# A change to a kernel

A Trainium2 kernel in Tile. Each change is traced through the code before it is run; then its result is given, and at the end why.

## The inputs

From the reference program:

~~~python
D_MODEL = 1024
BATCH = 1
SEQ = 512
DEPTH = 1
CHUNK = 64
Q_BLOCK = 128
DA_HEADS = 4
DA_HEAD_DIM = 64
DA_WIDTH = DA_HEADS * 2 * DA_HEAD_DIM
SB_HEADS = 8
SB_HEAD_DIM = 64
SB_WIDTH = SB_HEADS * SB_HEAD_DIM
MIX_WIDTH = DA_WIDTH + SB_WIDTH
IN_WIDTH = 3 * DA_WIDTH + 3 * SB_WIDTH
REL_BUCKETS = 32
REL_MAX_DIST = 128
N_GROUPS = 4
EXPERTS_PER_GROUP = 8
N_EXPERTS = N_GROUPS * EXPERTS_PER_GROUP
TOP_K = 2
EXPERT_HIDDEN = 512
MOE_BLOCK = 256
EPS = 1e-6
CTX_LEN = 256
GRID_W = 64
FOURIER_GROUPS = 4
FOURIER_GROUP_DIM = 128
FOURIER_WIDTH = FOURIER_GROUPS * FOURIER_GROUP_DIM
MLA_HEADS = 8
QK_NOPE_DIM = 64
QK_ROPE_DIM = 32
V_HEAD_DIM = 64
Q_LORA_RANK = 256
KV_LORA_RANK = 128
MIX_WIDTH_2 = FOURIER_WIDTH + MLA_HEADS * V_HEAD_DIM
KV_COL = FOURIER_WIDTH + Q_LORA_RANK
IN_WIDTH_2 = FOURIER_WIDTH + Q_LORA_RANK + KV_LORA_RANK + QK_ROPE_DIM
D_FF = -(-8 * D_MODEL // (3 * 256)) * 256
ROPE_BASE = 10000.0
NORM_EPS = 1e-6
_drawn_inputs = setup_inputs
def setup_inputs(seed=0):
    out = dict(first_inputs(seed))
    for name, value in second_inputs(seed + 1).items():
        if name != "x":
            out[name + "_2"] = value
    return out
def setup_inputs(seed=0):
    import zlib
    import numpy as np
    out = dict(_drawn_inputs(seed))
    spreads = {}
    factors = {'qn_g': 2.677,
     'kn_g': 3.153,
     'lam_q1': 62.068,
     'sb_out_g': 2.824,
     'b_router_g': 53.608,
     'b_router_e': 6.544,
     'ctx_2': 3.155,
     'g_q_a_2': 8.0,
     'g_kv_a_2': 2.978,
     'lam_k2': 2.77,
     'subln_g': 4.071,
     'g_ffn': 2.86,
     'b_ada_2': 3.83,
     'g_post_mix_2': 4.877,
     'g_pre_ffn_2': 3.261,
     'g_post_ffn_2': 4.54}
    for name, (base, spread) in spreads.items():
        noise = np.random.default_rng([zlib.crc32(name.encode()), seed]).standard_normal(out[name].shape)
        drawn = base * np.exp(spread * noise) if base else spread * noise
        out[name] = __import__('jax').numpy.asarray(drawn.astype(out[name].dtype))
    for name, factor in factors.items():
        out[name] = (out[name] * factor).astype(out[name].dtype)
    return out
~~~

## The kernel

This version passes the check below. Parts that the changes do not touch are left out, as marked.

~~~python
import collections
import contextlib
import itertools
import math
import numpy as np
import concourse.bass as bass
from concourse import mybir
F32 = mybir.dt.float32
F32R = mybir.dt.float32r
BF16 = mybir.dt.bfloat16
I32 = mybir.dt.int32
AF = mybir.ActivationFunctionType
# ... lines 13 to 16 left out
P = 128
S = 512
D = 1024
NT = S // P
KD = D // P
EPS = 1e-6
NEG = -1e30
def constants():
# ... lines 25 to 31 left out
    tok = np.arange(S)
    f = np.float32(10000.0) ** (-np.arange(8, dtype=np.float32) / np.float32(8))
    ang = np.stack([(tok // 64)[:, None].astype(np.float32) * f, (tok % 64)[:, None].astype(np.float32) * f], 1)
    rope = np.stack([np.cos(ang), np.sin(ang)], 1)
    c["rope"] = np.ascontiguousarray(rope.reshape(NT, P, 32).transpose(1, 0, 2)).astype(np.float32)
    a = 2 * np.pi / S * (np.outer(np.arange(S), np.arange(256)) % S)
# ... lines 38 to 42 left out
    c["iota"] = np.arange(S, dtype=np.float32)[None, :]
# ... lines 44 to 57 left out
def packed(I):
    c = constants()
    f = lambda a: np.asarray(a).reshape(-1)
    rows = np.zeros((P, P), np.float32)
    r = 0
    for nm, k in ROWS:
        rows[r:r + k] = f(I[nm]).reshape(k, -1) if f(I[nm]).size == k * P else np.tile(f(I[nm]), 2)
        r += k
    sq = c.pop("sq")
    c["sq"] = np.concatenate([sq[:, :P], rows, sq[:, P:]], axis=1)
# ... lines 68 to 71 left out
    c["flat"] = np.concatenate([f(c.pop("iota")), f(I["b_router_g"]), f(I["b_router_e"])])[None]
# ... lines 73 to 75 left out
_INS = ['x', 'w_in', 'w_o', 'w1', 'w3', 'w2', 'ctx_2', 'w_ada_2', 'w_in_2', 'w_q_b_2', 'w_kv_b_2', 'w_fourier_2',
# ... lines 77 to 80 left out
class K:
    def __init__(self, tc, I, out, upto=9):
        self.tc, self.nc, self.I, self.out = tc, tc.nc, I, out
        self.n = 0
        self.upto = upto
        with (
            tc.tile_pool(name="const", bufs=1) as cp,
            tc.tile_pool(name="keep", bufs=1) as kp,
            tc.tile_pool(name="sm", bufs=4) as sm,
            tc.tile_pool(name="dram", bufs=1, space=DRAM) as dp,
        ):
            self.cp, self.kp, self.sm, self.dp = cp, kp, sm, dp
            pool = lambda nm, bufs=1: tc.tile_pool(name=nm, bufs=bufs, reuse_waits="tile")
            with tc.tile_pool(name="xgp", bufs=2) as self.xp, contextlib.ExitStack() as banks:
                banks.enter_context(self.banks())
                with (pool("wsp", 3) as self.sp, tc.tile_pool(name="wst", bufs=NW) as self.wp,
                      tc.tile_pool(name="p1", bufs=1) as p1):
# ... lines 98 to 111 left out
    def banks(self):
        tc = self.tc
        with (
            tc.tile_pool(name=self.name("acc"), bufs=4, space=PSUM, reuse_waits="tile") as self.pa,
            tc.tile_pool(name=self.name("ps"), bufs=3, space=PSUM, reuse_waits="tile") as self.pq,
            tc.tile_pool(name=self.name("po"), bufs=1, space=PSUM, reuse_waits="tile") as self.po,
        ):
            yield
    def name(self, s):
        self.n += 1
        return f"{s}_{self.n}"
    def psum(self):
        t = self.pq.tile([P, 512], F32, tag="ps", name=self.name("ps"))
        return t
# ... lines 126 to 133 stand in the diff
        return tuple(self.kp.tile([P, 4, S], F32R, tag=f"{b}{i}", name=self.name(f"{b}{i}")) for b in ("hi", "lo"))
    def both(self):
        return self.picker([self.half(0), self.half(1)])
    @staticmethod
    def picker(hs):
        return lambda k, s=slice(None): tuple(b[:, k % 4, s] for b in hs[k // 4])
    def xg(self, dt=F32):
        return self.xp.tile([P, 4, 512], dt, tag="xg", name=self.name("xg"))
    def slot(self, dt=F32):
        return self.wp2.tile([P, 2048], dt, tag="w", name=self.name("w"))
    def expert(self, ws, tiles=None):
        out = []
        for i in range(2):
            out.append([])
# ... lines 148 to 159 stand in the diff
        return self.wp.tile([P, 4096], F32, tag="w", name=self.name("w"))
    def chunk(self, src):
        w = self.big()
        k, n = src.shape[1], src.shape[2]
        v = w[:, :k * n].rearrange("p (k n) -> p k n", k=k)
        self.nc.sync.dma_start(v, src)
        return v
    def split(self, src, gain=None, dst=None, eng=None):
        nc = self.nc
        m, n = src.shape
        if dst is None:
            dst = [self.sp.tile([P, 512], F32R, tag=f"w{b}", name=self.name(f"w{b}"))[:m, :n] for b in ("hi", "lo")]
        if gain is not None:
            self.split_to(*dst, src, gain)
            return dst
        hi, lo = dst
        nc.scalar.activation(hi, src, AF.Copy)
        (eng or nc.vector).tensor_tensor(lo, src, hi.bitcast(F32), ALU.subtract)
        return hi, lo
    def mm3(self, out, a, b, first, last):
# ... lines 180 to 182 left out
        mm(out, a[1], b[0], start=False, stop=last)
    def rsqrt(self, ss, scale, n):
        m = self.sm.tile([P, 16], F32, tag="rs_m", name=self.name("rs_m"))[:, :n]
        y = self.sm.tile([P, 16], F32, tag="rs_y", name=self.name("rs_y"))[:, :n]
        t = self.sm.tile([P, 16], F32, tag="rs_t", name=self.name("rs_t"))[:, :n]
# ... lines 188 to 190 left out
    def rsqrt1(self, scale, s0, s1=None):
        v = self.nc.vector
        m = self.sm.tile([P, 1], F32, tag="r1_m", name=self.name("r1_m"))
        y = self.sm.tile([P, 1], F32, tag="r1_y", name=self.name("r1_y"))
        t = self.sm.tile([P, 1], F32, tag="r1_t", name=self.name("r1_t"))
# ... lines 196 to 199 left out
    def newton(self, m, y, t):
        v = self.nc.vector
        v.tensor_scalar(y.bitcast(I32), m.bitcast(I32), -0.5, 1597463007.0 - 2.0 ** 22 - 2.0 ** 30, ALU.mult, ALU.add)
        for _ in range(3):
# ... lines 204 to 211 left out
        nc, I, cp = self.nc, self.I, self.cp
# ... lines 213 to 229 left out
        ps = self.psum()
# ... lines 231 to 239 left out
        nc, I, cp = self.nc, self.I, self.cp
# ... lines 241 to 254 left out
    def norm_rows(self, src, sq):
        nc = self.nc
        nt = src.shape[1]
        ss = self.sm.tile([P, 16], F32, tag="ss", name=self.name("ss"))
        for t in range(nt):
            nc.scalar.activation(sq[:, :D], src[:, t, :], AF.Square, accum_out=ss[:, t:t + 1])
        return self.rsqrt(ss[:, :nt], 1.0 / D, nt)
    def split_to(self, hi, lo, src, gain):
        nc = self.nc
        nc.scalar.activation(hi, src, AF.Identity, scale=gain)
        nc.vector.scalar_tensor_tensor(lo, src, gain, hi.bitcast(F32), ALU.mult, ALU.subtract)
    def phase1(self, p1):
        nc, I, tc = self.nc, self.I, self.tc
        v, sc, te, gp = nc.vector, nc.scalar, nc.tensor, nc.gpsimd
        T = lambda shape, nm, dt=F32, bufs=1: p1.tile(shape, dt, tag=nm, bufs=bufs, name=self.name(nm))
# ... lines 270 to 273 left out
        parts = [[self.xg(F32R) for _ in range(2)], [T([P, 4, S], nm, F32R) for nm in ("daq", "dak")]]
        gain = lambda k: self.cv("g_attn", k)
        def columns(t):
            for i in range(2):
# ... lines 278 to 280 left out
                hi, lo = (b[:, :, t * P:(t + 1) * P] for b in halves[i])
                pv = ps.rearrange("p (j q) -> p j q", j=4)
                sc.activation(hi, pv, AF.Copy)
                v.tensor_tensor(lo, pv, hi.bitcast(F32), ALU.subtract)
        columns(0)
        ac = [self.accum() for _ in range(NT)]
        for t in range(NT):
            s = slice(t * P, (t + 1) * P)
            for k in range(KD):
                wb = [b[k // 4][:, k % 4, :] for b in parts]
                if t == 0:
                    self.split(w[:, k, :], gain(k), wb)
# ... lines 293 to 295 left out
        ss = self.sm.tile([P, 16], F32, tag="ss", name=self.name("ss"))
        for t in range(NT):
            for i in range(2):
                sc.activation(T([P, S], "nsq", bufs=2), self.xin[:, t, i * S:(i + 1) * S], AF.Square,
# ... lines 300 to 304 left out
        for i, f in enumerate((0.125, -0.125)):
            v.tensor_scalar(rq[:, i, :], rx, f, None, ALU.mult)
        dav = [T([P, S], f"dav{t}") for t in range(NT)]
# ... lines 308 to 314 left out
        ps, ps2 = self.psum(), self.psum()
# ... lines 316 to 322 left out
        bias = T([P, 4, S], "bias")
        a = sk[:, :512]
        for i in range(4):
            nc.sync.dma_start(bias[32 * i:32 * i + 32],
                              bass.AP(a.tensor, a.offset + 127 - 32 * i, [[639, 32], [640 * 32, 4], [1, S]]))
# ... lines 328 to 340 left out
        rrow = T([P, S], "wt", bufs=3)
        ps = self.psum()
        for t in range(NT):
            te.matmul(ps[:, t * P:(t + 1) * P], rx[:, t:t + 1].to_broadcast([P, P]), self.ident, start=True, stop=True)
        sc.activation(rrow, ps, AF.Copy)
        halves = [slice(64 * a, 64 * a + 64) for a in range(2)]
        sbq = self.kp.tile([P, 4, 2, S], F32R, tag="x", name="sbq")
        sbk = [[T([P, S], f"sb{'qk'[a]}{j}", F32R) for a in range(2)] for j in range(4)]
        klo = self.xg(F32R)
        sbv = self.xg()
        sbv = [sbv[:, t, :] for t in range(NT)]
        daq = T([P, 4, S], "daq")
        dak = T([P, 4, S], "dak")
        def proj_cols(c, dst, lo, twice):
            w = self.chunk(win[:, :, c * 512:(c + 1) * 512])
            ac = [self.accum() for _ in range(4)]
            for k in range(KD):
                wh, wl = self.split(w[:, k, :], gain(k))
                for j in range(4):
                    s = slice(j * P, (j + 1) * P)
                    self.mm3(ac[j], (wh[:, s], wl[:, s]), hx(k), k == 0, k == KD - 1)
                yield
            for j in range(4):
                t = ac[j]
                if twice:
                    t = T([P, S], "g", bufs=3)
                    v.tensor_tensor(t, ac[j], rrow, ALU.mult)
                his = [b[r] for b, r in zip(dst[j], halves)]
                for r, hi in zip(halves, his):
                    sc.activation(hi, t[r], AF.Copy)
                for r, hi in zip(halves, his):
                    v.tensor_tensor(lo[j][r], t[r], hi.bitcast(F32), ALU.subtract)
                for a in range(2):
                    o = halves[1 - a]
                    gp.dma_start(dst[j][a][o], (dst[j][a] if twice else lo[j])[halves[a]])
        def proj_rows(c, done):
            w = self.chunk(win[:, :, c * 512:(c + 1) * 512])
            ac = [self.accum() for _ in range(4)]
            for k in range(KD):
                wb = self.split(w[:, k, :], gain(k))
                for t in range(NT):
                    s = slice(t * P, (t + 1) * P)
# ... lines 383 to 385 left out
                yield
# ... lines 387 to 453 left out
        def attention(kinds, fill):
            turns = [(f, t, j) for f in kinds for t in range(4) for j in range(4)]
            todo = collections.defaultdict(list)
# ... lines 457 to 511 left out
        def da_front(t, h):
# ... lines 513 to 530 left out
            if h == 0:
                nr.append(self.sm.tile([P, 4], F32, tag="nr", name=self.name("nr")))
# ... lines 533 to 556 left out
        def out_split(n):
# ... lines 558 to 562 left out
            for k in range(4):
                src = self.wo_raw[:, k, n * 512:n * 512 + 512]
                hi, lo = (b[:, k, :] for b in self.wos[n])
# ... lines 566 to 575 left out
        def gate():
# ... lines 577 to 582 left out
        nc, I = self.nc, self.I
        v, sc, te, gp = nc.vector, nc.scalar, nc.tensor, nc.gpsimd
# ... lines 585 to 595 left out
    def ada_chunk(self, T, cs, wa, c):
        nc, I = self.nc, self.I
        v, sc, te, gp = nc.vector, nc.scalar, nc.tensor, nc.gpsimd
        ba = self.cols[:, self.col["b_ada_2"]:self.col["b_ada_2"] + 48]
        w = self.chunk(wa[:, :, c * 512:(c + 1) * 512])
        ps = self.accum()
# ... lines 602 to 605 left out
        ev = self.hid()
        sc.activation(ev, ps, AF.Copy)
        cs = slice(c * 512, c * 512 + 512)
        for i in range(2 if c < 4 else 1):
            nc.scalar.dma_start(self.adr[:, i, cs], ev[i:97 + i:32, :])
    def ada_end(self, T):
        nc, kp = self.nc, self.kp
        v, te, gp = nc.vector, nc.tensor, nc.gpsimd
        ra = self.hid().rearrange("p (j c) -> p j c", j=4)[:64]
        for i, n in enumerate((48, 16)):
            gp.dma_start(ra[48 * i:48 * i + n], self.adr[:, i, :n * P].rearrange("j (b p) -> b j p", p=P))
        ps = self.psum()
        for j in range(4):
            te.matmul(ps[:, :64], ra[:, j, :], self.ident[:64, :64], start=j == 0, stop=j == 3)
        ba = self.cols[:, self.col["b_ada_2"]:self.col["b_ada_2"] + 48]
        v.tensor_tensor(self.mod[:, :48], ps[:, :48], ba, ALU.add)
        v.tensor_tensor(self.mod[:, 48:], ps[:, 48:64], ba[:, :16], ALU.add)
        gm = T([P, 16], "gmc")
        for i, nm in enumerate(("g_post_mix_2", "g_post_ffn_2")):
            g = self.cols[:, self.col[nm]:self.col[nm] + KD]
            v.tensor_tensor(gm[:, 8 * i:8 * i + 8], self.mod[:, 16 + 24 * i:24 + 24 * i], g, ALU.mult)
        ps = self.psum()
        te.transpose(ps[:16, :P], gm, self.ident)
        gr = T([16, P], "gmr")
        v.tensor_copy(gr, ps[:16, :P])
        self.gm = self.dp.tile([2, D], F32, name="gm")
        gp.dma_start(self.gm.rearrange("i (k p) -> (i k) p", p=P), gr)
        self.gain = kp.tile([P, 3, KD], F32, name="gain")
        for i, (nm, m) in enumerate((("g_pre_mix_2", 8), ("g_pre_ffn_2", 32), ("g_pre_mix_2", 56))):
            g = self.cols[:, self.col[nm]:self.col[nm] + KD]
            v.scalar_tensor_tensor(self.gain[:, i, :], self.mod[:, m:m + 8], 1.0, g, ALU.add, ALU.mult)
        self.shift = [self.mod[:, i:i + 8] for i in (0, 24, 48)]
    def modulated(self, src, which, dst, tmp):
        nc = self.nc
        v, sc, te, gp = nc.vector, nc.scalar, nc.tensor, nc.gpsimd
        nt = src.shape[1]
        n = nt * P
        for k in range(KD):
            ps = self.accum()
            for t in range(nt):
                te.transpose(ps[:, t * P:(t + 1) * P], src[:, t, k * P:(k + 1) * P], self.ident)
            h = tmp()
            hi, lo = dst(k)
            v.tensor_scalar(h[:, :n], ps[:, :n], self.gain[:, which, k:k + 1], self.shift[which][:, k:k + 1],
                            ALU.mult, ALU.add)
            sc.activation(hi, h[:, :n], AF.Copy)
            gp.tensor_tensor(lo, h[:, :n], hi.bitcast(F32), ALU.subtract)
            yield
    def latent(self, ps, rows, ss, gains, dst):
# ... lines 655 to 657 left out
        nc.vector.tensor_scalar(rows, ps, rs, None, ALU.mult)
        for i, (g, d) in enumerate(zip(gains, dst)):
            tp = self.accum()
            nc.tensor.transpose(tp[:, :P], rows[:, i * P:(i + 1) * P], self.ident)
            self.split_to(*d, tp[:, :P], g)
    def sumsq(self, ps, junk, ss=None):
        if ss is None:
            ss = self.sm.tile([P, 1], F32, tag="ss1", name=self.name("ss1"))
        self.nc.scalar.activation(junk, ps, AF.Square, accum_out=ss)
        return ss
    def context(self, junk, xv, w, tmp):
        nc = self.nc
        v, sc, te, gp = nc.vector, nc.scalar, nc.tensor, nc.gpsimd
# ... lines 671 to 674 left out
        hl = [self.slot(F32R).rearrange("p (k s) -> p k s", k=KD) for _ in range(2)]
        dst = lambda k: [b[:, k, :] for b in hl]
        yield
        yield from self.modulated(xv, 2, dst, tmp)
        ac = [self.accum() for _ in range(NC)]
        for k in range(KD):
            wb = self.split(w[:, k, :])
            for t in range(NC):
                s = slice(t * P, (t + 1) * P)
                self.mm3(ac[t][:, :160], [d[:, s] for d in dst(k)], wb, k == 0, k == KD - 1)
        yield
        for t in range(NC):
            s = slice(t * P, (t + 1) * P)
# ... lines 688 to 691 left out
            yield
    def router_operands(self):
        nc, I = self.nc, self.I
        v, gp = nc.vector, nc.gpsimd
        T = lambda shape, nm, dt=F32: self.cp.tile(shape, dt, name=self.name(nm))
        tt, ts = v.tensor_tensor, v.tensor_scalar
        E, CAP = 32, 64
        flat = T([P, S + 36], "flat")
        nc.sync.dma_start(flat, I["flat"].to_broadcast([P, S + 36]))
        iota, br = flat[:, :S], flat[:, S:]
# ... lines 702 to 712 left out
        ts(desc, iota[:, :8], -1.0, 8.0, ALU.mult, ALU.add)
        iota1 = T([P, CAP], "iota1")
        ts(iota1, iota[:, :CAP], 1.0, None, ALU.add)
        self.router = iota, iota1, desc, g2, wr, br, rt, tok1, small
    def phase2(self, p2):
        nc, I, tc = self.nc, self.I, self.tc
        v, sc, te, gp = nc.vector, nc.scalar, nc.tensor, nc.gpsimd
        T = lambda shape, nm, dt=F32, bufs=1: p2.tile(shape, dt, tag=nm, bufs=bufs, name=self.name(nm))
        tt, ts, stt = v.tensor_tensor, v.tensor_scalar, v.scalar_tensor_tensor
        E, CAP = 32, 64
        iota, iota1, desc, g2, wr, br, rt, tok1, _ = self.router
        load = {}
        def weights(i):
            if i < E // 2 and i not in load:
                load[i] = [self.expert([I[nm][0, 2 * i + a].rearrange("(p k) n -> p k n", p=P) for a in range(2)])
                           for nm in ("w1", "w3", "w2")]
# ... lines 729 to 732 left out
        Ab = T([P, NT, E], "Ab", BF16)
        rk = T([P, NT, E], "rk")
        st = T([P, NT, 84], "st")
        rs = T([P, NT, 4, 2, 9], "rs", F32R)
        def project(t, n):
            cs = slice(n * 512, n * 512 + 512)
            ac = self.accum()
# ... lines 740 to 744 left out
            junk = T([P, S], "pm")
            sc.activation(junk, x, AF.Square, accum_out=st[:, t, n:n + 1])
        def logits(t):
            xk = self.x[:, t, :].rearrange("q (p k) -> q k p", k=KD)
            ps = self.psum()
            for i in range(2):
# ... lines 751 to 753 left out
                hT = self.hid()
                sc.activation(hT, pt, AF.Copy)
                for k in range(4):
                    te.matmul(ps[:, :36], hT[:, k * P:(k + 1) * P], wr[:, 4 * i + k, :],
                              start=i + k == 0, stop=i + k == 4)
            return ps
        def route(t, ps, rstd):
            f = st[:, t, 4:]
            pos = iter(range(80))
            def new(n):
                i = next(pos)
                for _ in range(n - 1):
                    next(pos)
# ... lines 767 to 792 left out
            for u in range(t + 1):
                te.matmul(ps[:, 64:64 + E], self.tri if u == t else self.ones, Ab[:, u, :], start=u == 0, stop=u == t)
            stt(rk[:, t, :], ps[:, 64:64 + E], 1.0, Ab[:, t, :], ALU.add, ALU.mult)
# ... lines 796 to 808 left out
        def spread(t, rstd):
            if hs[t // 2] is None:
                hs[t // 2] = self.half(1 - t // 2)
            hi, lo = hv(t, 0), hv(t, 1)
            xk = self.x[:, t, :].rearrange("q (p k) -> q k p", k=KD)
            r = lambda b: b.rearrange("q (k p) -> q k p", k=KD)
            sc.activation(r(hi), xk, AF.Copy, scale=rstd)
            if t == 2:
                for h in (slice(0, KD // 2), slice(KD // 2, KD)):
                    xs = T([P, S], "pm").rearrange("q (k p) -> q k p", p=P)
                    gp.tensor_scalar(xs, xk[:, h], rstd, None, ALU.mult)
                    gp.tensor_tensor(r(lo)[:, h], xs, r(hi)[:, h].bitcast(F32), ALU.subtract)
            else:
                stt(r(lo), xk, rstd, r(hi).bitcast(F32), ALU.mult, ALU.subtract)
        def onehot(G, u, t):
            tt(G[:, t, :].rearrange("p (e s) -> p e s", e=4), iota1[:, None, :].to_broadcast([P, 4, CAP]),
               rk[:, t, u * 4:(u + 1) * 4, None].to_broadcast([P, 4, CAP]), ALU.is_equal)
        def gather(xg, G, ks):
            for k in ks:
                ps = self.psum()
                for i, (b, t) in enumerate((b, t) for t in range(NT) for b in range(2)):
                    te.matmul(ps[:, :2 * P], hv(t, b)[:, k * P:(k + 1) * P], G[:, t, :],
                              start=i == 0, stop=i == 2 * NT - 1)
                scaled(xg[:, k, :], ps[:, :2 * P], k)
        def scaled(dst, ps, k):
            if k % 2:
                sc.activation(dst, ps, AF.Copy, scale=g2[:, k:k + 1])
            else:
                ts(dst, ps, g2[:, k:k + 1], None, ALU.mult)
        def slots(G, u):
            ps = self.psum()
# ... lines 840 to 847 stand in the diff
            pv = ps[:, :36].rearrange("p (j b c) -> p j b c", j=2, b=2)
            cols = T([P, 2, 9], "slot_col")
            v.tensor_copy(cols, pv[:, :, 0, :])
            tt(cols, cols, pv[:, :, 1, :], ALU.add)
            cf = cols.rearrange("p j c -> p (j c)")
            gc = T([P, 2, 2], "gc", bufs=2)
            e = 4 * (u % 2)
# ... lines 855 to 861 stand in the diff
        for i, (t, n) in enumerate(((0, 0), (0, 1), (1, 0), (1, 1), (2, 1), (3, 1), (2, 0), (3, 0))):
            project(t, n)
            if i in (1, 3, 6, 7):
                rstd[t] = self.rsqrt1(1.0 / D, st[:, t, 0:1], st[:, t, 1:2])
                ps = logits(t)
                route(t, ps, rstd[t])
                onehot(G, 0, t)
        for t in range(NT):
            spread(t, rstd[t])
        def table():
            ps = self.psum()
            for t in range(NT):
# ... lines 874 to 886 stand in the diff
            tt(past, past, blk[:, 0, None, :].to_broadcast([P, NB, E]), ALU.mult)
            v.tensor_reduce(tab[:, :, 1], past, AX.X, ALU.add)
            tt(tab[:, :, 1], iota1[:, :NB], tab[:, :, 1], ALU.subtract)
            ts(tab[:, :, 1], tab[:, :, 1], float(CAP), None, ALU.mult)
            tabi = T([1, NB + 1], "tabi", I32)
            v.tensor_copy(tabi[:, :NB], tab[:1, :, 0])
            v.tensor_copy(tabi[:, NB:], blk[:1, 2, E - 1:])
            return tab, tabi
        NB, NX = 15, S // CAP - 1
        new_xg = lambda: self.xg().rearrange("p a (b s) -> p (a b) s", b=2)
        xg = new_xg()
        acs = [self.accum() for _ in range(4)] + [self.psum() for _ in range(3)]
        acs.append(self.po.tile([P, 512], F32, tag="o", name=self.name("o")))
        part = lambda k: acs[k][:, :2 * P]
        for t in range(NT):
            for k in range(KD):
                for b in range(2):
                    te.matmul(part(k), hv(t, b)[:, k * P:(k + 1) * P], G[:, t, :],
# ... lines 905 to 934 stand in the diff
            v.tensor_copy(cur, tab[:, bass.ds(ib, 1), :].rearrange("p o i -> p (o i)"))
# ... lines 936 to 942 stand in the diff
                tt(pk[:, t], rk[:, t, :].rearrange("p (g e) -> p g e", g=4), eq4, ALU.mult)
            v.tensor_reduce(rv[:, :, 0], pk.rearrange("p t g e -> p t (g e)"), AX.X, ALU.add)
            for t in range(NT):
                tt(pk[:, t], rt[:, t, :, :8], eq4, ALU.mult)
            v.tensor_reduce(rv[:, :, 1], pk.rearrange("p t g e -> p t (g e)"), AX.X, ALU.add)
            v.tensor_copy(rv[:, :, 2], tok1)
            ts(rv[:, :, 0], rv[:, :, 0], cur[:, 1:2], None, ALU.subtract)
            G = new_G()
            for t in range(NT):
                ts(G[:, t, :CAP], iota1, rv[:, t, 0:1], None, ALU.is_equal)
            ps = self.psum()
            for t in range(NT):
                te.matmul(ps[:CAP, :2], G[:, t, :CAP].bitcast(F32), rv[:, t, 1:], start=t == 0, stop=t == NT - 1)
            gc = T([P, 2, 2], "gc", bufs=2)
            v.tensor_copy(gc[:CAP, 0, :1], ps[:CAP, :1])
            ts(gc[:CAP, 1, :1], ps[:CAP, 1:2], -1.0, None, ALU.add)
            xg = new_xg()
            for k in range(KD):
                ps = self.psum()
                for i, (b, t) in enumerate((b, t) for t in range(NT) for b in range(2)):
                    te.matmul(ps[:, :CAP], hv(t, b)[:, k * P:(k + 1) * P], G[:, t, :CAP],
                              start=i == 0, stop=i == 2 * NT - 1)
# ... lines 965 to 971 stand in the diff
        w = [half(self.slot(), 416) for _ in range(2)]
        for i in range(2):
            self.nc.sync.dma_start(w[i], win[:, 4 * i:4 * i + 4, 512:928])
        ws = [[half(self.slot(F32R), 416) for _ in range(2)] for _ in range(2)]
        self.wl = lambda k: [b[k // 4][:, k % 4, :] for b in ws]
        self.free = [self.slot() for _ in range(6)]
        wu = [half(self.slot(), 512) for _ in range(2)]
        for i in range(2):
            self.nc.sync.dma_start(wu[i], win[:, 4 * i:4 * i + 4, :512])
        self.wu = lambda k: wu[k // 4][:, k % 4, :]
        def split_next():
            for k in range(KD):
# ... lines 984 to 1027 stand in the diff
        with contextlib.ExitStack() as again:
            with pool("mix") as self.pm:
                self.mix = [None, None]
                heads = pool("heads")
                self.ph = heads.__enter__()
                with pool("p3f") as p:
                    self.fourier(p, u)
                banks.close()
                with pool("p3b") as p:
                    self.attend2(p)
                heads.__exit__(None, None, None)
                again.enter_context(self.banks())
                with pool("p3c") as p:
                    y = p.tile([P, NT, D], F32, name="y_mix")
                    ready = self.mix_out(p, y)
                    halves = [self.half(0), self.half(1)]
                    tmp = lambda: p.tile([P, S], F32, tag="h", bufs=2, name=self.name("h"))
# ... lines 1045 to 1048 left out
    def pair(self, tag):
        t = self.pm.tile([P, 4096], F32R, tag=tag, name=self.name(tag))
        t = t.rearrange("p (b k s) -> p b k s", b=2, k=4)
        return t[:, 0], t[:, 1]
    def project2(self, p):
        nc, I = self.nc, self.I
        v, sc, te, gp = nc.vector, nc.scalar, nc.tensor, nc.gpsimd
        T = lambda shape, nm, dt=F32, bufs=1: p.tile(shape, dt, tag=nm, bufs=bufs, name=self.name(nm))
        tmp = lambda: T([P, S], "h", bufs=2)
        win = I["w_in_2"][0].rearrange("(k p) n -> p k n", p=P)
        rows, xn0, xn1, xc, wc, junk = self.free
        xn = [xn0, xn1]
        rows = rows[:, :NT * 416].rearrange("p (t n) -> p t n", t=NT)
# ... lines 1062 to 1069 left out
        lat = [self.xg(F32R).rearrange("p a s -> p (a s)") for _ in range(2)]
        self.qa = [b[:, :2 * S].rearrange("p (k s) -> p k s", k=2) for b in lat]
        self.kv = [b[:, 2 * S:2 * S + 768] for b in lat]
# ... lines 1073 to 1076 left out
        ac = [self.accum() for _ in range(NT)]
        later = []
        def finish(t):
            row = rows[:, t, :]
            sc.activation(row, ac[t][:, :416], AF.Copy)
            ss = self.sm.tile([P, 2], F32, tag="ssn", name=self.name("ssn"))
            cols = slice(0, 256), slice(256, 384)
            for i, c in enumerate(cols):
                sc.activation(T([P, 256], "sq")[:, :c.stop - c.start], row[:, c], AF.Square,
                              scale=(1.0 / 16, 2 ** -3.5)[i], accum_out=ss[:, i:i + 1])
            rs = self.rsqrt(ss, 1.0, 2)
            for i, c in enumerate(cols):
                v.tensor_scalar(row[:, c], row[:, c], rs[:, i:i + 1], None, ALU.mult)
            self.rotate(self.kr[:, 2 + t, None, :], row[:, None, 384:], t, T)
            def turn():
                s = slice(t * P, (t + 1) * P)
                ps = self.accum()
                for i in range(3):
                    te.transpose(ps[:, i * P:(i + 1) * P], row[:, i * P:(i + 1) * P], self.ident)
# ... lines 1096 to 1098 left out
            later.append(turn)
        for t in (0, 0, 1, 2, 3):
            next(nt[t])
        for t in range(NT):
            for k in range(KD):
                wb = self.wl(k)
                if k == 2 and t < NT - 1:
                    next(nt[t + 1])
                self.mm3(ac[t][:, :416], hx(k, slice(t * P, (t + 1) * P)), wb, k == 0, k == KD - 1)
            finish(t)
        ac = self.others()
        for k in range(KD):
            wh, wl = self.split(self.wu(k))
            for j in range(4):
                s = slice(j * P, (j + 1) * P)
# ... lines 1114 to 1116 left out
            for _ in range(3):
                next(context, None)
        for _ in context:
            pass
        u = self.half(1)
        for j in range(4):
            sc.activation(u[0][:, j, :], ac[j], AF.Copy)
            v.tensor_tensor(u[1][:, j, :], ac[j], u[0][:, j, :].bitcast(F32), ALU.subtract)
        return u
    def fourier(self, p, u):
        nc, I = self.nc, self.I
        v, sc, te, gp = nc.vector, nc.scalar, nc.tensor, nc.gpsimd
        T = lambda shape, nm, dt=F32, bufs=1: p.tile(shape, dt, tag=nm, bufs=bufs, name=self.name(nm))
        tmp = self.pm.tile([P, 4096], F32, tag="mix0", name=self.name("dft"))
# ... lines 1131 to 1140 left out
        heads = self.heads(0, kt, self.accum, tmp[:, 3328:], tmp[:, 2816:3328])
        for _ in range(4):
            next(heads)
        ab = [T([P, 4, 2, P], f"ab{b}", F32R) for b in range(2)]
        for i in range(2):
# ... lines 1146 to 1148 left out
            sc.activation(ab[0][:, :, i, :], pv, AF.Copy)
# ... lines 1150 to 1153 left out
        for t in range(NT):
            sc.activation(dh[0][:, t], dt[:, t], AF.Copy)
# ... lines 1156 to 1158 left out
        def first(g):
            ua = [b[:, g % 2] for b in um]
            for t in range(NT):
                ps = self.psum()
                s = slice(t * P, (t + 1) * P)
# ... lines 1164 to 1166 left out
                sc.activation(ua[0][:, t], pv, AF.Copy)
# ... lines 1168 to 1171 left out
        for g in range(4):
            cs = [self.accum() for _ in range(2)]
# ... lines 1174 to 1183 left out
            sc.activation(c1, cs[0][:, :258], AF.Copy)
            f = T([P, S], "f", bufs=1)
# ... lines 1186 to 1188 left out
            hi, lo = (b[:, g, :] for b in self.mix[0])
            sc.activation(hi, f, AF.Copy)
            gp.tensor_tensor(lo, f, hi.bitcast(F32), ALU.subtract)
            for _ in range(3):
                next(heads, None)
        for _ in heads:
            pass
    def heads(self, g, kt, bank, wqv, wkv):
        nc, I = self.nc, self.I
        v, sc, te, gp = nc.vector, nc.scalar, nc.tensor, nc.gpsimd
        T = lambda shape, nm, dt=F32, bufs=1: self.ph.tile(shape, dt, tag=nm, bufs=bufs, name=self.name(nm))
# ... lines 1200 to 1207 left out
        def columns(r, dst, s):
# ... lines 1209 to 1212 left out
            sc.activation(dst[0][:96, :, s], pv, AF.Copy)
            v.tensor_tensor(dst[1][:96, :, s], pv, dst[0][:96, :, s].bitcast(F32), ALU.subtract)
        wks = self.split(wkv)
        wqs = [self.split(wqv[:, k, :]) for k in range(2)]
        last = None
        for i in range(6 + NT):
            r = T([P, 4, 96], "rows", bufs=2)
            ps = bank()
            if i < 6:
                t, dst = i, kT
                s = slice(t * P, (t + 1) * P)
# ... lines 1224 to 1227 left out
            else:
                t, dst = i - 6, qT
                s = slice(t * P, (t + 1) * P)
# ... lines 1231 to 1234 left out
            sc.activation(r[:, :, :64], pv[:, :, :64], AF.Copy)
            if last:
                columns(*last)
            last = r, dst, s
            yield
        columns(*last)
    def rotate(self, dst, src, t, T):
        v = self.nc.vector
        nh = src.shape[1]
# ... lines 1244 to 1247 left out
        for i in range(2):
            v.tensor_tensor(m[2 * i], h(src, i), cos, ALU.mult)
            v.tensor_tensor(m[2 * i + 1], h(src, 1 - i), sin, ALU.mult)
        v.tensor_tensor(h(dst, 0), m[0], m[1], ALU.subtract)
        v.tensor_tensor(h(dst, 1), m[2], m[3], ALU.add)
    def attend2(self, p):
        nc, tc = self.nc, self.tc
        v, sc, te, gp = nc.vector, nc.scalar, nc.tensor, nc.gpsimd
        T = lambda shape, nm, dt=F32, bufs=1: p.tile(shape, dt, tag=nm, bufs=bufs, name=self.name(nm))
        scale = 96.0 ** -0.5
        self.mix[1] = self.pair("mix1")
        with (
            tc.tile_pool(name="ps_s", bufs=2, space=PSUM, reuse_waits="tile") as pss,
            tc.tile_pool(name="ps_t", bufs=3, space=PSUM, reuse_waits="tile") as pst,
            tc.tile_pool(name="ps_o", bufs=1, space=PSUM, reuse_waits="tile") as pso,
        ):
# ... lines 1264 to 1296 left out
            def end(g, t, o, sums):
# ... lines 1298 to 1300 left out
                def turn():
# ... lines 1302 to 1305 left out
                    hi, lo = (b[:, 2 * g:2 * g + 2, t * P:(t + 1) * P] for b in self.mix[1])
# ... lines 1307 to 1313 left out
            for g in range(2):
# ... lines 1315 to 1320 left out
                todo = collections.defaultdict(list)
# ... lines 1322 to 1346 left out
        self.nc.scalar.activation(junk, ac, AF.Square, accum_out=ss)
# ... lines 1348 to 1354 left out
    def normed_tile(self, which, t, y, dst, tmp):
        nc = self.nc
        v, sc, te, gp = nc.vector, nc.scalar, nc.tensor, nc.gpsimd
        ss = self.sm.tile([P, 2], F32, tag="ssn", name=self.name("ssn"))[:, :1]
        x = self.x[:, t, :]
        sc.activation(y, x, AF.Square, accum_out=ss)
# ... lines 1361 to 1363 left out
        for i in range(2):
# ... lines 1365 to 1376 left out
            hi, lo = (b[:, :, t * P:(t + 1) * P] for b in dst[i])
# ... lines 1378 to 1384 left out
        for _ in range(2):
# ... lines 1386 to 1392 left out
        nc, I = self.nc, self.I
        wo = I["w_out_2"][0].rearrange("(k p) n -> p k n", p=P)
        ho = self.picker(self.mix)
        T = lambda shape, nm, dt=F32, bufs=1: p.tile(shape, dt, tag=nm, bufs=bufs, name=self.name(nm))
# ... lines 1397 to 1400 left out
        ac = [self.accum() for _ in range(NT)]
# ... lines 1402 to 1422 left out
        ac = [self.accum() for _ in range(4)]
# ... lines 1424 to 1433 left out
    def ffn(self, p, hx, first):
        nc, I = self.nc, self.I
        v, sc, te, gp = nc.vector, nc.scalar, nc.tensor, nc.gpsimd
        T = lambda shape, nm, dt=F32, bufs=1: p.tile(shape, dt, tag=nm, bufs=bufs, name=self.name(nm))
# ... lines 1438 to 1465 left out
        for n in range(2):
            cs = slice(n * 512, n * 512 + 512)
            ac = [self.accum() for _ in range(NT)]
            for c in range(3):
                nj = 8 if c < 2 else 6
                w = self.chunk(wd[:, c * 8:c * 8 + nj, cs])
                last = n == 1 and c == 2
# ... lines 1473 to 1511 left out
~~~

## The check

Each version is built for the chip and then run in the instruction-level simulator with its race detector on. The run must end, and the outputs must be finite and agree with the reference within bounds. A version can fail by a data race, a semaphore race, a deadlock, NaN or inf, wrong values, a read of memory that it has not written, or a refusal by the build. The simulator fills memory that was never written with NaN and refuses most reads of bytes that still belong to an earlier tile. Tile gives a tile its slot at its first write; tiles of one tag take their slots in the order in which the code first writes them, while other ready work may be reordered; a deadlock over slots is found when the kernel is built.

## Change 1, to the kernel above

~~~diff
--- before.py
+++ after.py
@@ -126,8 +126,8 @@
     def accum(self):
         t = self.pa.tile([P, 512], F32, tag="acc", name=self.name("acc"))
         return t
-    def hid(self):
-        return self.sm.tile([P, S], F32, tag="hid", bufs=2, name=self.name("hid"))
+    def hid(self, dt=F32):
+        return self.sm.tile([P, S], dt, tag="hid", bufs=2, name=self.name("hid"))
     def others(self):
         return [self.psum() for _ in range(3)] + [self.po.tile([P, 512], F32, tag="o", name=self.name("o"))]
     def half(self, i):
@@ -148,12 +148,8 @@
             for src in ws:
                 k, n = src.shape[1], src.shape[2]
                 w = tiles.pop(0) if tiles else self.slot()
-                if k == KD:
-                    w = w.rearrange("p (k n) -> p k n", n=n)
-                    self.nc.sync.dma_start(w, src[:, i * k // 2:(i + 1) * k // 2, :])
-                else:
-                    w = w.rearrange("p (k n) -> p k n", k=k)
-                    self.nc.sync.dma_start(w, src[:, :, i * n // 2:(i + 1) * n // 2])
+                w = w.rearrange("p (k n) -> p k n", n=n)
+                self.nc.sync.dma_start(w, src[:, i * k // 2:(i + 1) * k // 2, :])
                 out[i].append(w)
         return out
     def big(self):
@@ -840,8 +836,9 @@
             for t in range(NT):
                 te.matmul(ps[:18, :2 * P], rs[:, t, u // 2].rearrange("p b c -> p (b c)"), G[:, t, :],
                           start=t == 0, stop=t == NT - 1)
-            row = T([P, S], "pm")[:18, :2 * P]
+            row = T([18, 2 * P], "row")
             sc.activation(row, ps[:18, :2 * P], AF.Copy)
+            yield
             ps = self.psum()
             for j in range(2):
                 te.transpose(ps[:, 18 * j:18 * j + 18], row[:, j * P:(j + 1) * P], self.ident[:18, :18])
@@ -855,7 +852,7 @@
             v.tensor_copy(gc[:64, 0, :], cf[:64, e:e + 12:11])
             v.tensor_copy(gc[64:, 0, :], cf[64:, e + 1:e + 13:11])
             ts(gc[:, 1, :], cf[:, 8:18:9], -1.0, None, ALU.add)
-            return gc
+            yield gc
         rstd = [None] * NT
         new_G = lambda: T([P, NT, 4 * CAP], "G", F32R)
         G = new_G()
@@ -874,13 +871,13 @@
                 te.matmul(ps[:, :E], self.ones, Ab[:, t, :], start=t == 0, stop=t == NT - 1)
             lim = T([P, NX], "lim")
             ts(lim, iota1[:, :NX], float(CAP), None, ALU.mult)
-            more = T([P, E, NX], "more")
+            more = T([P, 480], "past")[:, :E * NX].rearrange("p (e x) -> p e x", e=E)
             tt(more, ps[:, :E, None].to_broadcast([P, E, NX]), lim[:, None, :].to_broadcast([P, E, NX]), ALU.is_gt)
             blk = T([P, 3, E], "blk")
             v.tensor_reduce(blk[:, 0, :], more, AX.X, ALU.add)
             v.memset(blk[:, 1, :], 1.0)
             v.tensor_tensor_scan(blk[:, 2, :], blk[:, 1, :], blk[:, 0, :], 0.0, ALU.mult, ALU.add)
-            past = T([P, NB, E], "past")
+            past = T([P, 480], "past").rearrange("p (b e) -> p b e", b=NB)
             tt(past, blk[:, 2, None, :].to_broadcast([P, NB, E]), iota[:, :NB, None].to_broadcast([P, NB, E]), ALU.is_le)
             tab = T([P, NB, 2], "tab")
             v.tensor_reduce(tab[:, :, 0], past, AX.X, ALU.add)
@@ -905,30 +902,47 @@
                               start=t + b == 0, stop=t + b == NT)
         for k in range(KD):
             scaled(xg[:, k, :], part(k), k)
-        gc = slots(G, 0)
+        _, gc = slots(G, 0)
+        combine = []
         for i in range(E // 2):
             u = i // 2 + 1
+            todo = [[] for _ in range(5)]
+            j = i % 2
             if 0 < i < E // 2 - 2:
                 if i % 2 == 0 or i == 1:
                     nx = new_xg()
                     G = new_G()
                     for t in range(NT):
                         onehot(G, u, t)
-                    ngc = slots(G, u)
-                gather(nx, G, range(4 * (i % 2) if i > 1 else 0, 4 * (i % 2) + 4))
-            j = i % 2
+                    sl = slots(G, u)
+                    todo[1].append(lambda s=sl: next(s))
+                    got = []
+                    todo[3].append(lambda s=sl, g=got: g.append(next(s)))
+                    if i == 1:
+                        todo[0].append(lambda x=nx, g=G: gather(x, g, range(4)))
+                k0 = 4 * j
+                todo[2].append(lambda x=nx, g=G, k=k0: gather(x, g, (k, k + 1)))
+                todo[3].append(lambda x=nx, g=G, k=k0: gather(x, g, (k + 2, k + 3)))
+            for p, f in zip((0, 1), combine):
+                todo[p].append(f)
+            if i == 1:
+                todo[4].append(lambda: self.ada_end(T))
             weights(i)
             w1, w3, w2 = load.pop(i)
             last = i == E // 2 - 1
             if last:
                 more = self.next_weights()
-            self.expert_pair(T, xg, j * P, w1, w3, w2, gc[:, 0, j:j + 1], gc[:, 1, j:j + 1], iota,
-                             self.split_next if last else None)
+                todo[4].append(self.split_next)
+            combine = self.expert_pair(T, xg, j * P, w1, w3, w2, gc[:, 0, j:j + 1], gc[:, 1, j:j + 1], iota, todo)
+            if last:
+                for f in combine:
+                    f()
             if j:
-                xg, gc = nx, ngc
+                xg = nx
+                if i < E // 2 - 1:
+                    gc, = got
             if i == 0:
                 tab, tabi = table()
-                self.ada_end(T)
         _, (nb,) = nc.values_load_multi_w_load_instructions(tabi[:, NB:], min_val=0, max_val=NB)
         with tc.For_i(0, nb, 1) as ib:
             cur = T([P, 2], "cur")
@@ -936,7 +950,7 @@
             ei = nc.sync.value_load(tabi[:, bass.ds(ib, 1)], min_val=0, max_val=E - 1)
             eq = T([P, E], "xeq")
             ts(eq, iota[:, :E], cur[:, 0:1], None, ALU.is_equal)
-            pk = T([P, NT, 4, 8], "xpk")
+            pk = T([P, 480], "past")[:, :128].rearrange("p (t g e) -> p t g e", t=NT, g=4)
             eq4 = eq.rearrange("p (g e) -> p g e", g=4)
             rv = T([P, NT, 3], "xrv")
             for t in range(NT):
@@ -965,7 +979,8 @@
                 ts(xg[:, k, :CAP], ps[:, :CAP], g2[:, k:k + 1], None, ALU.mult)
             w1, w3, w2 = (self.expert([I[nm][0, bass.ds(ei, 1)].rearrange("o (p k) n -> p (o k) n", p=P)],
                                       more[2 * i:2 * i + 2]) for i, nm in enumerate(("w1", "w3", "w2")))
-            self.expert_pair(T, xg, 0, w1, w3, w2, gc[:, 0, :1], gc[:, 1, :1], iota)
+            for f in self.expert_pair(T, xg, 0, w1, w3, w2, gc[:, 0, :1], gc[:, 1, :1], iota):
+                f()
     def next_weights(self):
         half = lambda b, n: b[:, :4 * n].rearrange("p (k n) -> p k n", k=4)
         win = self.I["w_in_2"][0].rearrange("(k p) n -> p k n", p=P)
@@ -984,44 +999,58 @@
                 self.split(w[k // 4][:, k % 4, :], None, self.wl(k), self.nc.gpsimd)
         self.split_next = split_next
         return self.free
-    def expert_pair(self, T, xg, c0, w1, w3, w2, gate, tok, iota, between=None):
+    def expert_pair(self, T, xg, c0, w1, w3, w2, gate, tok, iota, todo=()):
         nc = self.nc
         v, sc, te, gp = nc.vector, nc.scalar, nc.tensor, nc.gpsimd
         ne = len(w1[0])
         m = 64 * ne
+        rows = [slice(64 * e, 64 * e + 64) for e in range(ne)]
+        def between(i):
+            for f in todo[i] if todo else ():
+                f()
         ac = [self.accum() for _ in range(2)]
-        for w, a in zip((w1, w3), ac):
-            for k in range(KD):
-                for e in range(ne):
-                    r = slice(64 * e, 64 * e + 64)
-                    te.matmul(a[r, :], xg[:, k, c0 + 64 * e:c0 + 64 * e + 64], w[k // 4][e][:, k % 4, :],
-                              start=k == 0, stop=k == KD - 1)
-        h = self.hid()
-        sc.activation(h[:m], ac[0][:m], AF.Silu)
+        for q in range(4):
+            w, a = (w1, w3)[q // 2][q % 2], ac[q // 2]
+            for k in range(4):
+                for e, r in enumerate(rows):
+                    c = c0 + 64 * e
+                    te.matmul(a[r, :], xg[:, 4 * (q % 2) + k, c:c + 64], w[e][:, k, :],
+                              start=q % 2 + k == 0, stop=q % 2 + k == 4)
+            if q == 1:
+                h = self.hid()
+                sc.activation(h[:m], ac[0][:m], AF.Silu)
+            elif q < 3:
+                between(q // 2)
         v.scalar_tensor_tensor(h[:m], ac[1][:m], gate[:m], h[:m], ALU.mult, ALU.mult)
+        between(2)
         ps = self.psum()
         for k in range(4):
             te.transpose(ps[:, k * m:(k + 1) * m], h[:m, k::4], self.ident[:m, :m])
         hT = self.hid().rearrange("p (k s) -> p k s", k=4)
-        v.tensor_copy(hT[:, :, :m], ps[:, :4 * m].rearrange("p (k s) -> p k s", k=4))
+        sc.activation(hT[:, :, :m], ps[:, :4 * m].rearrange("p (k s) -> p k s", k=4), AF.Copy)
+        between(3)
         pm = T([P, S], "pm", F32R)
         v.tensor_scalar(pm[:m], iota[:m], tok[:m], None, ALU.is_equal)
+        y = [self.accum() for _ in range(2)]
+        for k in range(4):
+            for n in range(2):
+                for e, r in enumerate(rows):
+                    te.matmul(y[n][r, :], hT[:, k, r], w2[k // 2][e][:, k % 2, n * 512:n * 512 + 512],
+                              start=k == 0, stop=k == 3)
+        between(4)
+        ys = []
         for n in range(2):
+            ys.append(self.split(y[n][:m], None, [T([P, S], f"y{b}", F32R)[:m] if n else self.hid(F32R)[:m]
+                                                  for b in ("hi", "lo")]))
+        def back(n):
             cs = slice(n * 512, n * 512 + 512)
-            y = self.accum()
-            for k in range(4):
-                for e in range(ne):
-                    r = slice(64 * e, 64 * e + 64)
-                    te.matmul(y[r, :], hT[:, k, r], w2[n][e][:, k, :], start=k == 0, stop=k == 3)
-            if n and between:
-                between()
-            yh, yl = self.split(y[:m])
             for t in range(NT):
                 ps = self.psum()
                 l = pm[:m, t * P:(t + 1) * P]
-                te.matmul(ps, l, yh, start=True, stop=False)
-                te.matmul(ps, l, yl, start=False, stop=True)
+                for i in range(2):
+                    te.matmul(ps, l, ys[n][i], start=i == 0, stop=i == 1)
                 v.tensor_tensor(self.x[:, t, cs], ps, self.x[:, t, cs], ALU.add)
+        return [lambda n=n: back(n) for n in range(2)]
     def phase3(self, u, banks):
         tc = self.tc
         pool = lambda nm: tc.tile_pool(name=nm, bufs=1, reuse_waits="tile")
~~~

### Trace

1. The hunks in order.
   - `hid` takes a dtype; tag "hid" keeps two slots of 2 KiB.
   - `expert` cuts every weight by k rows.
   - `slots` becomes a generator; its `row` moves from tag "pm" to a new tag "row" [18,256].
   - `table` puts `more` and `past` in tag "past" [P,480].
   - The main loop builds `todo` lists, defers `combine`, and moves `ada_end` to pair 1.
   - `pk` in the dynamic loop uses tag "past", and that loop runs the returned functions at once.
   - `expert_pair` reorders its matmuls, uses two "acc" banks for y, puts the split of y into "hid" and new tags "yhi"/"ylo", and returns `back`.

2. Does the new cut of w2 match its new reads? For w2 [512,1024], "(p k) n" gives k=4, n=1024. Half i takes rows 2i to 2i+1, which is 2·1024 = 2048 elements, one slot. The read `w2[k // 2][e][:, k % 2, n * 512:n * 512 + 512]` reaches k=3 as half 1, row 1. The contraction partner `h[:m, k::4]` puts hidden index 4p+k on partition p, the same layout. For w1, k=8 and n=512: four rows per half, as before. The indices agree.

3. First-layer flags: q=0, k=0 gives start, since `q % 2 + k == 0`. Only q odd with k=3 gives 4, so stop falls on the last of the eight. `xg[:, 4 * (q % 2) + k]` runs 0 to 7. Could the work placed between q=0 and q=1 break the open group? `between(0)` writes only "ps" banks, while the group sits in an "acc" bank. The Trainium skill's PSUM page says a starting matmul clears bits only in its own bank and written quadrants; rows 0-63 and 64-127 are separate quadrants, so e=0 and e=1 do not clear each other either. The y groups lie in two banks and start at k=0. Closed by bank and quadrant.

4. Slots of "hid" (two). Pair i writes h, hT, then ys[0] hi and lo. Pair i+1 calls `back(0)` in `between(0)`, before `h = self.hid()` at q=1, so both readers of the old hi and lo come earlier in the code than the next claimants. hT follows after `between(2)`. In pair 1, ra of `ada_end` is a third tile, claimed in `between(4)`: it takes h's slot, whose transposes are already written. Then hi takes hT's slot, whose last readers are the y matmuls above `between(4)`, and lo takes ra's, read by the four ada matmuls. No claimant precedes a reader that it needs finished, so no cycle forms here.

5. Single-slot tags with deferred readers. pm of pair i is read by back(0) and back(1) in `between(0)` and `between(1)` of pair i+1; the new pm is written after `between(3)`. "yhi"/"ylo" of pair i are read by back(1); the new ones follow `between(4)`. Had `row` stayed in "pm", its write in `between(1)` would stand before back(1) in that list; it has its own tag now. The last pair's functions run straight after it, and the dynamic loop runs its own inside the iteration. Each ys is thus read before replacement.

6. Banks: "acc" has four: two ac, two y. At the next pair ac reuses the two released by the Silu and the gate multiply, then y reuses those released by the split. "ps" has three; every gather, slots step, back and ada use evacuates its tile before the next claim needs it. `split_next` stands after all w2 matmuls, so the operand slots it waits for have no later readers. In the old code it also stood after the last w2 read and before the split; its writes remain behind the `wu` DMAs in code order.

7. Generator and index runs. `_, gc = slots(G, 0)` takes two yields and then the function ends, so unpacking holds.
   - i=1: u=1; nx gets k 0-3 in todo[0], 4-5 in todo[2], 6-7 in todo[3]; first and second `next` land in lists 1 and 3; then `gc, = got`.
   - i=2: u=2, k 0-3. i=3: the same G, nx and got, k 4-7.
   - i=12: u=7; i=13 completes it, xg and gc become u=7.
   - i=14: no gathers; i=15: the guard leaves gc alone, and got is not unpacked again.
   Closures bind by default arguments, so no late name is caught. `for p, f` does not disturb T, which binds p2.

8. Is a G, xg or gc overwritten early? The u=2 G is written by `onehot` at i=2, after every u=1 gather and the slots matmul at i=1. xg has two slots: at i=2 nx takes u=0's, read last in pair 1. gc has two: u=2's takes u=0's, whose gate and tok reads were in pairs 0 and 1. In pair 1 tok is read after `between(3)` makes the next gc, and that new one is in the other slot. All hold.

9. Tag "past": `more` uses 32·7 = 224 of 480 elements and is reduced into blk before the second tile's `tt(past, ...)`, which fills 15·32 = 480. That tile is reduced into tab before pk takes 128 in the loop. pk is written for every t before each reduce. No element is read unwritten.

10. Order of `ada_end`: its products `self.gain`, `self.shift` and `self.gm` have no reader in the printed rest of phase2. The modulated steps belong to phase 3 code. Its ra covers 64 partitions, and only these are read. Tile tracks the `self.adr` dependency.

11. Operand rules. The hT evacuation on ScalarE reads PSUM and writes SBUF, which is legal. The lo subtraction has one PSUM input and one SBUF input. `back` multiplies F32R pm by F32R ys, whereas hT and w2 are both F32; no mixture arises. With ne=1, m=64: `hid(F32R)[:64]`, `y[n][:64]` and pm[:64] are the only rows written and read. `row` is written whole before the transposes.

12. Space: about 4 KiB for y plus 1 KiB for row, minus 896 and 512 bytes for more and xpk, so roughly 3.6 KiB more per partition in pool `p2`. The pool totals depend on left-out lines and cannot be formed, so a build refusal remains a residual possibility only.

13. No fault was found. The riskiest access is the deferred read of ys[0] from the two "hid" slots; the line closing it is `elif q < 3:` with `between(q//2)` at q=0, which issues back(0) before h is claimed at q=1. The forecast is that the version passes, with space the chief remaining doubt.

Verdict before the run: it passes the check (chance of passing: 86 in 100).

### Result

The version passed the check. It also gave the right result on a Trainium2 chip.

## Why change 1 passed

A near version deadlocked:

~~~text
DeadlockException: Deadlock detected!
Tile G_778_3785 (needed by I-3786, InstTensorTensor from kernel.py::820) is waiting for a slot of tag 'G' of pool 'p2' (bufs=1); all of that tag's slots are held by G_731_3554.
Tile pm_770_3756 (needed by I-3757, InstTensorScalarPtr from kernel.py::1032) is waiting for a slot of tag 'pm' of pool 'p2' (bufs=1); all of that tag's slots are held by pm_711_3478.
Tile hid_725_3530 (needed by I-3531, InstDMACopy from kernel.py::612) is waiting for a slot of tag 'hid' of pool 'sm' (bufs=2); all of that tag's slots are held by hid_714_3498, hid_715_3499.
[cut]
~~~

From that version to this one:

~~~diff
--- before.py
+++ after.py
@@ -926,4 +926,6 @@
             for p, f in zip((0, 1), combine):
                 todo[p].append(f)
+            if i == 1:
+                todo[4].append(lambda: self.ada_end(T))
             weights(i)
             w1, w3, w2 = load.pop(i)
@@ -942,5 +944,4 @@
             if i == 0:
                 tab, tabi = table()
-                self.ada_end(T)
         _, (nb,) = nc.values_load_multi_w_load_instructions(tabi[:, NB:], min_val=0, max_val=NB)
         with tc.For_i(0, nb, 1) as ib:
~~~

The tightest place is tag "hid" of pool "sm", with two slots. A pair's `ys[0]` keeps both slots, as hi and lo, until `back(0)` reads them, and, except for the last pair and the dynamic loop, `back(0)` runs only in `between(0)` of the next pair. Any "hid" claim written between the split and that call waits for readers that stand later in the code.

The near version made that claim: after pair 0's `expert_pair` returned, `if i == 0:` called `self.ada_end(T)`, whose `ra = self.hid()` is filled by `gp.dma_start`. The message shows it: hid_725, needed by an InstDMACopy, waits while hid_714 and hid_715 hold both slots. The waits for 'G' and 'pm' are likely consequences of the same block; the message is cut and does not name the whole chain.

This version puts the call in `todo[4]` of pair 1. There `back(0)` of pair 0 has already run, h's transposes and the y matmuls stand before `between(4)`, and the new `ys` claims come after it. So `ra` takes a slot whose readers are all written earlier.

The rule is from the message and the given Tile behaviour: tiles of one tag are first written in code order, and a slot frees only after its tile's readers.

The trace in hindsight. The forecast was right. Step 4 decided it: it walked "hid" through pair 1 and placed `ra` after h's transposes and before the new hi and lo, the point on which the near version failed. Step 13 names the same deferred read, though it credits only `back(0)` before h and not the place of `ada_end`. Step 8 says "u=2's takes u=0's, whose gate and tok reads were in pairs 0 and 1", and after that "In pair 1 tok is read after `between(3)` makes the next gc"; both are sound. Step 12 rested on left-out pool sizes, and step 10 on unprinted readers of `self.gain`; the pass settles the space doubt.

To carry over. When a change keeps a tile alive into the next loop trip, list every claim of that tag written between its making and its deferred last read, helper calls such as `ada_end` included, and count them against the tag's bufs.
